# A change to a kernel

A Trainium2 kernel in raw Bass. Each change is traced through the code before it is run; then its result is given, and at the end why.

## The inputs

From the reference program:

~~~python
D_MODEL = 1024
BATCH = 1
SEQ = 256
DEPTH = 1
D_MIX = D_MODEL
HEAD_DIM = 64
D_ATTN = D_MIX // 2
D_CONV = D_MIX - D_ATTN
N_HEADS = D_ATTN // HEAD_DIM
N_KV = 2
HPG = N_HEADS // N_KV
KV_DIM = N_KV * HEAD_DIM
N_MIX_GROUPS = D_MIX // HEAD_DIM
CONV_WIDTH = 3
CMP_LEN = 32
CMP_STRIDE = 16
CMP_HIDDEN = 256
SLC_LEN = 64
N_SELECT = 16
WINDOW = 512
Q_BLOCK = 128
N_BUCKETS = 32
MAX_DISTANCE = 128
N_GROUPS = 8
EXPERTS_PER_GROUP = 8
N_EXPERTS = N_GROUPS * EXPERTS_PER_GROUP
TOP_K = 2
D_EXPERT = D_MODEL // 2
MOE_BLOCK = 128
FORCED_SCORE = 1e4
EPS = 1e-6
N_IN = D_ATTN + 6 * KV_DIM + 3 * N_HEADS + 3 * D_CONV
DEPTH_2 = 2
GRID_W = 64
CTX_LEN = 256
FOURIER_HEADS = 4
FOURIER_HEAD_DIM = D_MODEL // 8
FOURIER_WIDTH = FOURIER_HEADS * FOURIER_HEAD_DIM
N_Q_HEADS = (D_MODEL // 2) // HEAD_DIM
N_KV_HEADS = 2
GQA_GROUP = N_Q_HEADS // N_KV_HEADS
ATTN_WIDTH = N_Q_HEADS * HEAD_DIM
KV_WIDTH = N_KV_HEADS * HEAD_DIM
Q_END = FOURIER_WIDTH + ATTN_WIDTH
WINDOW_2 = 128
def setup_inputs(seed=0):
    out = dict(first_inputs(seed))
    for name, value in second_inputs(seed + 1).items():
        if name != "x":
            out[name + "_2"] = value
    return out
def setup_inputs(seed=0):
    import zlib
    import numpy as np
    out = dict(_drawn_inputs(seed))
    spreads = {}
    factors = {'b_ada': 3.81,
     'norm1_w': 5.698,
     'q_norm_w': 8.0,
     'k_norm_w': 8.0,
     'cmp_pos_k': 8.0,
     'cmp_pos_v': 3.447,
     'out_norm_w': 7.807,
     'norm2_w': 8.0,
     'b_group': 8.0,
     'b_expert': 8.0,
     'ctx_2': 3.863,
     'norm_mix_g_2': 10.471,
     'norm_ffn_g_2': 9.528,
     'attn_sink_2': 8.0,
     'ada_b_2': 2.675,
     'pool_scale_2': 5.573}
    for name, (base, spread) in spreads.items():
        noise = np.random.default_rng([zlib.crc32(name.encode()), seed]).standard_normal(out[name].shape)
        drawn = base * np.exp(spread * noise) if base else spread * noise
        out[name] = jnp.asarray(drawn.astype(out[name].dtype))
    for name, factor in factors.items():
        out[name] = (out[name] * factor).astype(out[name].dtype)
    return out
~~~

## The kernel

This version passes the check below. Parts that the changes do not touch are left out, as marked.

~~~python
import math
from contextlib import ExitStack
import numpy as np
import concourse.bass as bass
from concourse import mybir
F32 = mybir.dt.float32
F32R = mybir.dt.float32r
I32 = mybir.dt.int32
ACT = mybir.ActivationFunctionType
ALU = mybir.AluOpType
AX = mybir.AxisListType
P = 128
T = 256
NT = T // P
D = 1024
KD = D // P
HD = 64
NH = 8
NKV = 2
PAIRS = NH // NKV
EPS = 1e-6
NEG = -1.0e30
SCALE = HD ** -0.5
# ... lines 24 to 55 left out
for _n, _w in [("ident", 128), ("tri", 128), ("ones", 128), ("bd", 128), ("sel", 512), ("iota", SLOTS), ("rev", 8),
# ... lines 57 to 78 left out
MIX_CUTS = (0, 512, 1024, 1280)
class Chain:
    def __init__(self, eng, sem):
        self.eng, self.sem, self.n, self.i = eng, sem, 0, None
    def __call__(self, ins):
        ins.then_inc(self.sem, 1)
        self.n += 1
        at = self.n if self.i is None else self.i * self.per + (self.before + self.n)
        self.eng.wait_ge(self.sem, at)
    def enter(self, i, per):
        self.before, self.n, self.i, self.per = self.n, 0, i, per
# ... lines 90 to 92 left out
def build(nc, A, out):
    with ExitStack() as ctx:
# ... lines 95 to 106 left out
        sem = lambda n: ctx.enter_context(nc.semaphore(n))
        modcol = sb("modcol", [P, 3, 32])
        cw2 = sb("cw2", [P, 2, 2, HD])
# ... lines 110 to 118 left out
        x = sb("x", [P, NT, D])
        xn = sb("xn", [P, NT, D])
        hT = sb("hT", [P, KD, T])
        mixT = sb("mixT", [P, KD, T])
        gB = sb("gB", [P, D])
# ... lines 124 to 128 left out
        ringR, hTR, mixTR, arenaR = (parts(*a) for a in (
            ("ring", [P, NS, CHUNK]), ("hT", [P, KD * T]), ("mixT", [P, KD * T]), ("arena", [P, ARENA])))
        ps = ctx.enter_context(nc.psum_tensor("ps", [P, 8, 512], F32))
# ... lines 132 to 148 left out
        ident, ones, tri = C("ident"), C("ones"), C("tri")
# ... lines 150 to 198 left out
        XeT = mixT[:, :, 0:P]
        gsil = take(FE)
        hexp = gsil
        SGT = prod[:, 0:T]
        heT = prod[:, T:T + FE].rearrange("p (f s) -> p f s", f=FE // P)
        Ye = take(D)
        wrA = Ye[:, 256:256 + KD * 72].rearrange("p (k n) -> p k n", k=KD)
        before8 = prod[:, 384:448].rearrange("p (i j) -> p i j", i=8)
        above, equal = (prod[:, n:n + 128].rearrange("p (t i j) -> p t i j", t=NT, i=8) for n in (128, 256))
        assert at[0] <= 5120
        side = (arena[:, 5120:5120 + CHUNK], modrow[:, 512:512 + CHUNK])
        rk = hTf
        at[0] = 5120
        conb = take(NCONB)
        at[0] = 5120 + CHUNK
        ctx_in = take(NT * D).rearrange("p (t d) -> p t d", t=NT)
        at[0] = 0
        u2 = take(1024).rearrange("p (t n) -> p t n", t=NT)
        T1 = take(2048).rearrange("p (h c n) -> p h c n", h=4, c=2)
        q2 = take(1024).rearrange("p (t n) -> p t n", t=NT)
# ... lines 219 to 225 stand in the diff
        PT2 = xnf.rearrange("p (a n) -> p a n", a=4)
        ctxT = ctx_in.rearrange("p t d -> p (t d)").rearrange("p (k t) -> p k t", k=KD)
        sinkB = small[:, 186:194]
        nM2, s1, s2, se = (small[:, 196 + 4 * n:200 + 4 * n] for n in range(4))
        M3 = small[:, 136:184].rearrange("p (i t h m) -> p i t h m", i=PAIRS, t=NT, h=2)
        cexc, cssc = small[:, 216:218], small[:, 218:220]
        AcolC, BcolC = small[:, 220:228], small[:, 228:236]
        warm = small[:, 236:237]
        rs1 = small[:, 240:244]
        gs = arena[:, 0:1024].rearrange("p (b n) -> p b n", b=4)
        hid = arena[:, 1024:2048].rearrange("p (b n) -> p b n", b=4)
        gL = arenaR[:, 1024:2048].rearrange("p (b n) -> p b n", b=4)
        gH = arenaR[:, 2048:3072].rearrange("p (b n) -> p b n", b=4)
        hH, hL = mixTR, hTR
        rowB = arena[:, 3072:3072 + D]
        poolw = arena[:, 4096:4096 + 2048].rearrange("p (k n) -> p k n", k=KD)
        slot = lambda n, r=ring: r[:, (RMO + n) % NS, :]
        w13, w13L = ((slot(2, r), slot(0, r)) for r in (ring, ringR))
        w13H = (slot(-2, ringR), slot(-1, ringR))
        w2, w2L = ((slot(3, r)[:, 0:2 * D], slot(1, r)[:, 0:2 * D]) for r in (ring, ringR))
        w2H = (slot(3, ringR)[:, 2 * D:4 * D], slot(1, ringR)[:, 2 * D:4 * D])
        def CB(n):
            return conb[:, CONB[n][0]:CONB[n][1]]
        loaded = [sem(f"ring_loaded{s}") for s in range(NS)]
        ring_used = sem("ring_used")
        con_in, x_in, bias_in, bias2_in, tab_in, misc_in, btab_out, out_done = map(
            sem, ["con_in", "x_in", "bias_in", "bias2_in", "tab_in", "misc_in", "btab_out", "out_done"])
        zeroed, cond_ready = sem("zeroed"), sem("cond_ready")
        chainD, chainD2, chainA = sem("chain_dve"), sem("chain_dve2"), sem("chain_act")
        ada_ev, col_tr, col_ev = map(sem, ["ada_ev", "col_tr", "col_ev"])
        nrm_sq, nrm_xn, nrm_tr, nrm_hT = map(sem, ["nrm_sq", "nrm_xn", "nrm_tr", "nrm_hT"])
        x_new, mod_ready = sem("x_new"), sem("mod_ready")
        y_first = sem("y_first")
        win_act, win_dve, q_first = map(sem, ["win_act", "win_dve", "q_first"])
        cv_sq, cv_sum, cv_sd, cv_y, cv_mix = map(sem, ["cv_sq", "cv_sum", "cv_sd", "cv_y", "cv_mix"])
        blk_ready, hid_act, hidT_tr, hidT_ev, kc_mm, kc_n, kc_tr, kc_ready = map(
            sem, ["blk_ready", "hid_act", "hidT_tr", "hidT_ev", "kc_mm", "kc_n", "kc_tr",
                  "kc_ready"])
        tabr_mm, tabr_ev = sem("tabr_mm"), sem("tabr_ev")
        head_ss, head_sd, k_n, k_tr, k_ready = map(sem, ["head_ss", "head_sd", "k_n", "k_tr", "k_ready"])
        q_normed = sem("q_normed")
        a_qn, a_qtr, a_qT, a_s, a_w, a_M, a_E, a_T, a_Ps, a_Pw, a_O, a_done = map(
            sem, ["a_qn", "a_qtr", "a_qT", "a_s", "a_w", "a_M", "a_E", "a_T", "a_Ps", "a_Pw", "a_O", "a_done"])
        at_n, at_tr, at_mix = map(sem, ["at_n", "at_tr", "at_mix"])
        g_mm, g_ev = sem("g_mm"), sem("g_ev")
        lg_mm, lg_gx, lg_ex, lg_mask, lg_rank, xT_tr, xT_ev, ov_ready = map(
            sem, ["lg_mm", "lg_gx", "lg_ex", "lg_mask", "lg_rank", "xT_tr", "xT_ev", "ov_ready"])
        block2_in, context_in, row_in = sem("block2_in"), sem("context_in"), sem("row_in")
        cx_mod, cx_sd, cx_tr, cx_T = map(sem, ["cx_mod", "cx_sd", "cx_tr", "cx_T"])
        side_in = [sem(f"side_in{n}") for n in range(2)]
# ... lines 276 to 283 stand in the diff
        pool_in = sem("pool_in")
        p_tr, p_T, p_y = sem("p_tr"), sem("p_T"), sem("p_y")
        class Signals:
            def __init__(self, name):
                (self.sel, self.tok, self.tokT, self.silu, self.hid, self.tr, self.trT, self.yc, self.out) = (
                    sem(f"{name}_{n}") for n in ("sel", "tok", "tokT", "silu", "hid", "tr", "trT", "yc", "out"))
            def units(self, eng, i, n):
                if i is None:
                    aside = sum(u < n for u in SIDE)
                    if aside:
                        eng.wait_ge(side_used, aside)
                    eng.wait_ge(self.used, NS + RE + n - aside)
                else:
                    eng.wait_ge(self.used, i * UNITS + (self.before + n))
            def th(self, i, per=1, n=1, ahead=0):
                from_0 = ahead + (1 if i is not None and self.used is ring_used else 0)
                return per * from_0 + n if i is None else i * per + (per * from_0 + n)
        first, later = Signals("first"), Signals("later")
        ov_loaded = [sem(f"ov_loaded{s}") for s in range(NS)]
        ov_used = sem("ov_used")
        first.loaded, first.used, first.before = loaded, ring_used, NS + RE + UNITS - 2
        later.loaded, later.used, later.before = ov_loaded, ov_used, NS
# ... lines 306 to 315 left out
        def _(sp):
# ... lines 317 to 323 left out
            front = {n: (A["w_ada"][c], CHUNK) for c, n in enumerate(RA)}
            front.update({n: span(A["w_in"], IN_CUTS[c], IN_CUTS[c + 1]) for c, n in enumerate(RW)})
# ... lines 326 to 332 left out
            for n in range(UNITS):
                src = A[("w1", "w3", "w2")[n // 4]][0:1, n % 4].rearrange("q p n -> p (q n)")
                if n == SIDE[0]:
                    sp.wait_ge(a_done, PAIRS)
                    sp.dma_start(side[0], src).then_inc(side_in[0], 16)
                elif n == SIDE[1]:
# ... lines 339 to 342 left out
                    sp.dma_start(rk, span(A["mix_in"], MIX_CUTS[2], MIX_CUTS[3])[0]).then_inc(context_in, 16)
# ... lines 344 to 370 left out
            load(RM, *span(A["mix_in"], MIX_CUTS[2], MIX_CUTS[3]))
            load(RM + 1, *span(A["mix_in"], MIX_CUTS[1], MIX_CUTS[2]))
            load(RM + 3, A["ada_w_2"][12], CHUNK)
            load(RM + 4, *span(A["mix_in"], MIX_CUTS[0], MIX_CUTS[1]))
# ... lines 375 to 378 left out
            for c in range(2):
                load(RMO + c, A["mix_out"][c], CHUNK)
# ... lines 381 to 404 left out
            for n, (t, a) in enumerate(((0, 0), (0, 512), (1, 0), (1, 512))):
# ... lines 406 to 417 left out
        def _(act):
# ... lines 419 to 428 left out
            def norm(u, ready):
# ... lines 430 to 432 left out
                for t in range(NT):
                    act.wait_ge(*ready(t))
                    link(nc.scalar.activation(xn[:, t, :], x[:, t, :], ACT.Square, accum_out=ss[:, t:t + 1]))
                    nc.scalar.activation(sd2[:, t:t + 1], ss[:, t:t + 1], ACT.Sqrt, scale=1.0 / D, bias=epsc
# ... lines 437 to 476 left out
            nc.scalar.activation(sd24[0:NC, 0:2], SS[0:NC, 0:2], ACT.Sqrt, scale=1.0 / HD,
# ... lines 478 to 485 left out
            nc.scalar.activation(sq, ps[:, 0:2, :].rearrange("p b n -> p (b n)"), ACT.Sqrt, scale=1.0 / HD,
                                 bias=epsc).then_inc(cv_sd, 1)
            act.wait_ge(head_ss, 2)
            nc.scalar.activation(sd24[:, 16:24], SS[:, 16:24], ACT.Sqrt, scale=1.0 / HD, bias=epsc).then_inc(head_sd, 1)
            for t in range(NT):
# ... lines 491 to 496 left out
                nc.scalar.activation(sd24[:, 8 * t:8 * t + 8], SS[:, 8 * t:8 * t + 8], ACT.Sqrt, scale=1.0 / HD,
                                     bias=epsc).then_inc(head_sd, 1)
            for f in range(4):
                last = nc.scalar.activation(mixT[:, 4 + f, :], cT[:, f, :], ACT.Copy, scale=V("outn")[:, 4 + f:5 + f])
            last.then_inc(cv_sd, 1)
            q5 = q.rearrange("p t (h i d) -> p t h i d", h=2, d=HD)
# ... lines 503 to 516 left out
            for u in range(PAIRS):
                if u + 1 < PAIRS:
                    queries(u + 1)
                for b in range(2):
                    act.wait_ge(a_M, 2 * u + b + 1)
                    for h in range(2):
                        for ii, (lo, hi) in enumerate([(0, 256), (256, 384)]):
                            last = nc.scalar.activation(L[:, 2 * b + h, lo:hi], L[:, 2 * b + h, lo:hi], ACT.Exp,
                                                        bias=nM[:, h, 1 + b, ii:ii + 1], accum_out=SM[:, h, 1 + b, ii:ii + 1])
                    if b == 0:
                        for h in range(2):
                            for ii, lo in enumerate([C1, C0]):
# ... lines 529 to 533 left out
            act.wait_ge(a_done, PAIRS)
            act.dma_start(ctx_in, A["ctx"].rearrange("(t p) d -> p t d", p=P)).then_inc(context_in, 16)
            act.wait_ge(head_ss, 5)
            nc.scalar.activation(sd24[:, 0:16], SS[:, 0:16], ACT.Sqrt, scale=1.0 / HD, bias=epsc).then_inc(head_sd, 1)
# ... lines 538 to 546 left out
            nc.scalar.activation(cexc, cssc, ACT.Sqrt, scale=1.0 / D, bias=epsc).then_inc(cx_sd, 1)
            nc.scalar.activation(warm, epsc, ACT.Sqrt)
            for t in range(NT):
                act.wait_ge(x_new, t + 1)
                link(nc.scalar.activation(xn[:, t, :], x[:, t, :], ACT.Square, accum_out=ss[:, t:t + 1]))
                nc.scalar.activation(sd2[:, t:t + 1], ss[:, t:t + 1], ACT.Sqrt, scale=1.0 / D, bias=epsc
# ... lines 553 to 577 left out
            nc.scalar.activation(kvc.rearrange("p t n -> p (t n)"), ps[:, 1, :], ACT.Copy).then_inc(cx_T, 1)
# ... lines 579 to 592 left out
            for t in range(NT):
                act.wait_ge(first.out, NT * (E // QD - 1) + t + 1)
                link(nc.scalar.activation(xn[:, t, :], y[:, t, :], ACT.Square, accum_out=ss[:, t:t + 1]))
                nc.scalar.activation(sd2[:, t:t + 1], ss[:, t:t + 1], ACT.Sqrt, scale=1.0 / D, bias=epsc
# ... lines 597 to 602 left out
            nc.scalar.activation(kv2.rearrange("p t n -> p (t n)"), ps[:, 0, :], ACT.Copy).then_inc(m_ev, 1)
            done(act, RM + 1)
            nc.scalar.activation(q2.rearrange("p t n -> p (t n)"), flat(6, 8), ACT.Copy).then_inc(m_ev, 1)
            q52 = q2.rearrange("p t (h i d) -> p t h i d", h=2, d=HD)
            def queries2(u):
                if u:
                    act.wait_ge(b_qtr, u)
                nc.scalar.activation(qn2, q52[:, :, :, u:u + 1, :].rearrange("p t h i d -> p t h (i d)"), ACT.Copy,
                                     scale=SCALE).then_inc(b_qn, 1)
            def exponentials2(n):
                u, t = n // 2, n % 2
                act.wait_ge(b_M, n + 1)
                for h in range(2):
                    a = 2 * t + h
                    nc.scalar.activation(L2[:, a, 0:256], L2[:, a, 0:256], ACT.Exp, bias=nM2[:, a:a + 1],
                                         accum_out=s1[:, a:a + 1])
# ... lines 619 to 621 left out
                last.then_inc(b_E, 1)
            def copied2(n):
                act.wait_ge(b_T, n + 1)
                nc.scalar.activation(PT2[:, 2 * (n % 2), :], ps[:, 2 * (n % 2), :], ACT.Copy).then_inc(b_Pa, 1)
# ... lines 626 to 628 left out
            def mixed(h):
                act.wait_ge(f_y, h + 1)
                nc.scalar.activation(mixT[:, h, :], ps[:, 6, 0:T], ACT.Copy).then_inc(f_yev, 1)
# ... lines 632 to 698 left out
        def _(dve):
# ... lines 700 to 725 left out
            def norm(u):
                for t in range(NT):
                    dve.wait_ge(nrm_sq, NT * u + t + 1)
                    link(nc.vector.reciprocal(rstd[:, t:t + 1], sd2[:, t:t + 1]))
# ... lines 730 to 767 left out
            for v in range(2):
                pos = V("posk" if v == 0 else "posv")
                for g in range(2):
                    for half in range(2):
                        src = kvT2[:, v, g, 16 * half:16 * half + 240].rearrange("p (n m) -> p m n", m=16)[:, 0:16:2, :]
                        last = tt(blk[:, v, 8 * half:8 * half + 8, g, :], src,
                                  pos[:, 8 * half:8 * half + 8].unsqueeze(2).to_broadcast([P, 8, NC]), ALU.add)
            last.then_inc(blk_ready, 1)
            def head_squares(n, kk):
# ... lines 777 to 779 left out
                link(nc.vector.tensor_reduce(SS[:, 16 + 4 * n:20 + 4 * n], s4.rearrange("p (h d) -> p h d", d=HD), AX.X,
# ... lines 781 to 786 left out
            link(tt(tab[:, :, 0:256], tab[:, :, 0:256], C("cmask").unsqueeze(1).to_broadcast([P, NH, 256]), ALU.add))
# ... lines 788 to 803 left out
            link(nc.vector.reciprocal(sd24[0:NC, 2:4], sd24[0:NC, 0:2]))
            tt(kcn[0:NC, :].rearrange("p (g d) -> p g d", g=2), kcn[0:NC, :].rearrange("p (g d) -> p g d", g=2),
               sd24[0:NC, 2:4].unsqueeze(2).to_broadcast([NC, 2, HD]), ALU.mult).then_inc(kc_n, 1)
# ... lines 807 to 829 left out
            link(nc.vector.reciprocal(RS[:, 16:24], sd24[:, 16:24]))
            for n, kk in enumerate((ksv, kwg)):
                for t in range(NT):
                    k3 = kk[:, t, 0:P].rearrange("p (g d) -> p g d", g=2)
                    r = RS[:, 16 + 4 * n + 2 * t:18 + 4 * n + 2 * t].unsqueeze(2).to_broadcast([P, 2, HD])
                    last = tt(k3, k3, r, ALU.mult)
            last.then_inc(k_n, 1)
            qs = xnf[:, 1024:1536].rearrange("p (h d) -> p h d", d=HD)
            for t in range(NT):
                qt = q[:, t, :].rearrange("p (h d) -> p h d", d=HD)
                h8 = slice(8 * t, 8 * t + 8)
# ... lines 841 to 844 left out
                link(nc.vector.reciprocal(RS[:, h8], sd24[:, h8]))
                last = tt(qt, qt, RS[:, h8].unsqueeze(2).to_broadcast([P, 8, HD]), ALU.mult)
# ... lines 847 to 852 left out
            def conv_norm(a, b):
                return nc.vector.reciprocal(sq[:, a * T:b * T], sq[:, a * T:b * T])
# ... lines 855 to 878 left out
            def probabilities(u):
# ... lines 880 to 884 left out
                link(nc.vector.reciprocal(CO, CO))
                dve.wait_ge(win_act, 7)
                link(tt(COf, COf, G4[:, :, u, :], ALU.mult))
            def combined(u):
                dve.wait_ge(a_O, u + 1)
                link(tt(Ot.rearrange("p h b j d -> p h (b j) d"), ps[:, 6:8, 0:384].rearrange("p h (c d) -> p h c d", d=HD),
                        COf.unsqueeze(3).to_broadcast([P, 2, 6, HD]), ALU.mult))
# ... lines 892 to 906 left out
            tt(mixT[:, 4:8, :], mixT[:, 4:8, :], sq.rearrange("p (f t) -> p f t", f=4), ALU.mult).then_inc(cv_mix, 1)
# ... lines 908 to 920 left out
            dve.wait_ge(a_done, PAIRS)
            at3 = attn.rearrange("p j h d -> p (j h) d")
            sqa = zone[:, 0:1024].rearrange("p (h d) -> p h d", d=HD)
# ... lines 924 to 926 left out
            link(nc.vector.reciprocal(RS[:, 0:16], sd24[:, 0:16]))
            tt(at3, at3, RS[:, 0:16].unsqueeze(2).to_broadcast([P, 16, HD]), ALU.mult).then_inc(at_n, 1)
            dve.wait_ge(at_tr, 1)
            for j in range(4):
                last = ts(mixT[:, j, :], ps[:, 2 + j // 2, (j % 2) * T:(j % 2 + 1) * T], V("outn")[:, j:j + 1], None, ALU.mult)
# ... lines 932 to 937 left out
            tt(wrA, wr[:, :, :], Acol.unsqueeze(2).to_broadcast([P, KD, 72]), ALU.mult).then_inc(at_mix, 1)
            link(tt(before8, C("iota")[:, 0:8].unsqueeze(2).to_broadcast([P, 8, 8]),
                    C("iota")[:, 0:8].unsqueeze(1).to_broadcast([P, 8, 8]), ALU.is_gt))
# ... lines 941 to 943 left out
            link(nc.vector.reciprocal(cexc, cexc))
# ... lines 945 to 949 left out
            for c in range(2):
                half = slice(c * 512, (c + 1) * 512)
# ... lines 952 to 963 left out
            for b, ready in enumerate(((xT_tr, 3), (nrm_tr, 2))):
# ... lines 965 to 968 left out
            b2 = lambda ap: ap.unsqueeze(2).to_broadcast([P, NT, 8])
# ... lines 970 to 972 left out
            rev = C("rev").unsqueeze(1).to_broadcast([P, NT, 8])
# ... lines 974 to 983 left out
            link(tt(pv, lg[:, :, 8:72].rearrange("p t (g e) -> p t e g", g=8),
                    onehot_g.unsqueeze(2).to_broadcast([P, NT, 8, 8]), ALU.mult))
            link(nc.vector.tensor_reduce(ein, pv, AX.X, ALU.add))
            own = ein.unsqueeze(3).to_broadcast([P, NT, 8, 8])
            other = ein.unsqueeze(2).to_broadcast([P, NT, 8, 8])
            tt(above, other, own, ALU.is_gt)
            link(tt(equal, other, own, ALU.is_equal))
            link(tt(equal, equal, before8.unsqueeze(1).to_broadcast([P, NT, 8, 8]), ALU.mult))
# ... lines 992 to 995 left out
            tt(mt, onehot_g.unsqueeze(3).to_broadcast([P, NT, 8, 8]), o2.unsqueeze(2).to_broadcast([P, NT, 8, 8]),
# ... lines 997 to 1008 left out
            per_slot = lambda ap, cols: ap[:, :, cols].unsqueeze(3).to_broadcast([P, NT, QD, SLOTS])
            def select(S, cols):
                iota = C("iota")[:, 0:SLOTS].unsqueeze(1).to_broadcast([P, QD, SLOTS])
# ... lines 1012 to 1027 left out
            def expert_quad(S, i, cols, more):
# ... lines 1029 to 1033 left out
                dve.wait_ge(S.tr, S.th(i))
# ... lines 1035 to 1042 left out
            select(first, slice(0, QD))
# ... lines 1044 to 1046 left out
            link(nc.vector.reciprocal(gp, gsum))
            dve.wait_ge(lg_ex, 2)
            link(ts(w1c, rr, 1.0, None, ALU.add))
            link(nc.vector.reciprocal(w1c, w1c))
# ... lines 1051 to 1057 left out
            link(tt(gat[:, :, 0:E].rearrange("p t (g e) -> p t g e", g=8),
                    onehot_g.unsqueeze(3).to_broadcast([P, NT, 8, 8]), o1.unsqueeze(2).to_broadcast([P, NT, 8, 8]),
                    ALU.mult))
            weigh(first, slice(0, QD), 1)
            dve.wait_ge(g_ev, 2)
            expert_quad(first, None, slice(QD, 2 * QD), True)
# ... lines 1064 to 1076 left out
            rb = lambda ap: ap.unsqueeze(1).to_broadcast([P, NOV, E])
# ... lines 1078 to 1089 left out
            for n, index in enumerate(("eq", "eu")):
# ... lines 1091 to 1096 left out
            expert_quad(first, E // QD - 2, slice(E, E + QD), False)
# ... lines 1098 to 1114 left out
            def residual_ffn(l):
# ... lines 1116 to 1118 left out
                for t, cols, ready in ((0, slice(0, D), (f_out, out0)), (1, slice(0, 512), (y_first, 3 + l)),
                                       (1, slice(512, D), (f_out, out1))):
# ... lines 1121 to 1123 left out
                    if cols.stop == D:
                        last.then_inc(x_new, 1)
            def residual(b0, n, order, ready):
                dve.wait_ge(g_ev, n)
                for t, c in order:
                    ready(t, c)
                    cols = slice(c * 512, (c + 1) * 512)
# ... lines 1131 to 1135 left out
            for t in range(NT):
                dve.wait_ge(nrm_sq, 2 * NT + t + 1)
                link(nc.vector.reciprocal(rstd[:, t:t + 1], sd2[:, t:t + 1]))
# ... lines 1139 to 1144 left out
            def rope(v, heads, sig):
# ... lines 1146 to 1148 left out
                m = [xnf[:, n * 512:n * 512 + w].rearrange("p (t h f) -> p t h f", t=NT, h=heads) for n in range(4)]
                cs = [CB(n).rearrange("p (t f) -> p t f", t=NT).unsqueeze(2).to_broadcast([P, NT, heads, 32])
                      for n in ("rcos", "rsin")]
                for n, (a, b) in enumerate(((x1, 0), (x2, 1), (x1, 1), (x2, 0))):
                    for t in range(NT):
                        last = tt(m[n][:, t], a[:, t], cs[b][:, t], ALU.mult)
                link(last)
                for t in range(NT):
                    tt(x1[:, t], m[0][:, t], m[1][:, t], ALU.subtract)
                    last = tt(x2[:, t], m[2][:, t], m[3][:, t], ALU.add)
                last.then_inc(sig, 1)
            dve.wait_ge(m_ev, 1)
            dve.wait_ge(block2_in, 32)
            rope(kv2[:, :, 0:P], NKV, rope_k)
            split_w(RM + 4, 512)
            dve.wait_ge(m_ev, 2)
            dve.wait_ge(rope_k, 1)
            rope(q2, NH, rope_q)
# ... lines 1167 to 1173 stand in the diff
            def logits2(n):
                u, t = n // 2, n % 2
                a = slice(2 * t, 2 * t + 2)
                dve.wait_ge(b_s, n + 1)
                link(tt(L2[:, a, 0:256], ps[:, a, 0:256],
                        CB("wmask").rearrange("p (t n) -> p t n", t=NT)[:, t:t + 1, :].to_broadcast([P, 2, 256]), ALU.add))
                nc.vector.tensor_reduce(M3[:, u, t, :, 1], ps[:, a, 256:512], AX.X, ALU.max)
                link(nc.vector.tensor_reduce(M3[:, u, t, :, 0], L2[:, a, 0:256], AX.X, ALU.max))
                nc.vector.tensor_reduce(nM2[:, a], M3[:, u, t, :, :], AX.X, ALU.max, negate=True).then_inc(b_M, 1)
            def probabilities2(n):
                a = slice(2 * (n % 2), 2 * (n % 2) + 2)
                dve.wait_ge(b_T, n + 1)
                nc.vector.tensor_copy(PT2[:, 2 * (n % 2) + 1, :], ps[:, 2 * (n % 2) + 1, :]).then_inc(b_Pd, 1)
# ... lines 1187 to 1198 stand in the diff
                    dve.wait_ge(bias2_in, 48)
                m = modrow[:, 3072 + r * 512:3072 + (r + 1) * 512]
                tt(m, ps[:, 5, :], m, ALU.add).then_inc(ada_ev, 1)
            turned2(0)
            logits2(0)
            logits2(1)
            turned2(1)
            for n in range(8):
                probabilities2(n)
                if n < 6:
                    logits2(n + 2)
                if n in (1, 4, 7):
                    ada_third(n // 3)
                if n in (1, 3):
# ... lines 1213 to 1221 stand in the diff
                q = lambda v, n: v[:, n * 1024:(n + 1) * 1024]
                if 0 in quarters:
                    dve.wait_ge(w13_in[s], at if i is None else i * 16 + at)
                    for n in range(4):
                        last = high(q(w13H[s], n), q(w13[s], n))
                    link(last)
                for n in quarters:
                    last = low(q(w13L[s], n), q(w13[s], n), q(w13H[s], n))
                if 3 in quarters:
                    last.then_inc(w13_split, 1)
            def split2_high(g, i):
                s, at = g % 2, 16 * (g // 2 + 1)
                dve.wait_ge(w2_in[s], at if i is None else i * 16 + at)
                link(high(w2H[s], w2[s]))
            def split2_low(g):
                low(w2L[g % 2], w2[g % 2], w2H[g % 2]).then_inc(w2_split, 1)
            done(dve, RMO - 2)
            split13(0, None, range(4))
# ... lines 1240 to 1296 left out
            for t in range(NT):
                dve.wait_ge(nrm_sq, NT * 6 + t + 1)
                link(nc.vector.reciprocal(rstd[:, t:t + 1], sd2[:, t:t + 1]))
                for cols in (slice(0, 512), slice(512, D)):
# ... lines 1301 to 1303 left out
        def _(pe):
            mm, tr = nc.tensor.matmul, nc.tensor.transpose
# ... lines 1306 to 1317 left out
            def columns(l, a, b, bank):
                for n, c in enumerate(ADA_COLS[a:b]):
                    last = tr(ps[:, bank + n // 4, (n % 4) * P:(n % 4 + 1) * P],
                              modrow[:, l * 1536 + c * P:l * 1536 + (c + 1) * P], ident)
# ... lines 1322 to 1329 left out
            def busy(bank, n):
                for _ in range(n):
                    mm(ps[:, bank, 0:256], ident, C("sel")[:, 0:256], start=True, stop=True)
            def norm_tr(u, b0):
                for t in range(NT):
                    pe.wait_ge(nrm_xn, NT * u + t + 1)
                    for k in range(KD):
                        last = tr(ps[:, b0 + k // 2, (k % 2) * T + t * P:(k % 2) * T + (t + 1) * P],
                                  xn[:, t, k * P:(k + 1) * P], ident)
# ... lines 1339 to 1341 left out
            for h in range(NH):
                mm(ps[:, h, 0:384], relb[:, h:h + 1].to_broadcast([NB, P]), oh[:, :], start=True, stop=True
# ... lines 1344 to 1356 left out
            def product(o, h, w, h_first, split, w_low_first=False):
                for n, (a, b) in enumerate(((0, 0), (0, 1), (1, 0)) if w_low_first else ((0, 0), (1, 0), (0, 1))):
# ... lines 1359 to 1367 left out
            def tokens(n, w, cols, banks, split, first=None, parts=None):
# ... lines 1369 to 1371 left out
                c = slice(cols, cols + banks[0].shape[1])
                for t in range(NT):
                    q = slice(t * P, (t + 1) * P)
# ... lines 1375 to 1379 left out
            def features(n, w, tiles, b0, split, w_low_first=False):
                arrived(n + 1)
                wH, wL = parts_of(n, w)
                for f in range(tiles):
                    c = slice(f * P, (f + 1) * P)
# ... lines 1385 to 1416 left out
            for v in range(2):
                for p0 in ((0,) if v == 0 else (0, 32)):
                    for g in range(2):
                        for j in range(2):
                            last = mm(ps[p0:p0 + NC, 7, v * P + g * HD:v * P + (g + 1) * HD],
# ... lines 1422 to 1427 left out
            tr(ps[:, 7, 256:256 + NC], kcn[0:NC, :], ident[0:NC, 0:NC]).then_inc(kc_tr, 1)
# ... lines 1429 to 1443 left out
            for n, kk in enumerate((ksv, kwg)):
                for t in range(NT):
                    last = tr(ps[:, 2, n * T + t * P:n * T + (t + 1) * P], kk[:, t, 0:P], ident)
# ... lines 1447 to 1450 left out
            def queries(u):
                pe.wait_ge(a_qn, u + 1)
                for t in range(NT):
                    last = tr(ps[:, 1, 256 + t * P:256 + (t + 1) * P], qn[:, t, :, :].rearrange("p h d -> p (h d)"), ident)
                last.then_inc(a_qtr, 1)
            def scores(u):
                pe.wait_ge(a_qT, u + 1)
                for b, (kT, b0) in enumerate(((kTs, 2), (kTw, 4))):
# ... lines 1459 to 1462 left out
                    for h in range(2):
                        r = slice(64 * h, 64 * h + 64)
# ... lines 1465 to 1470 left out
            def transposes(u, b):
                pe.wait_ge(a_E, 2 * u + b + 1)
                for h in range(2):
                    for c in range(3):
                        last = tr(ps[:, 2 + 2 * b + h, c * P:(c + 1) * P], L[:, 2 * b + h, c * P:(c + 1) * P], ident)
                    if b == 0:
                        last = tr(ps[0:47, 2 + h, 384:512], L[:, h, C1:C1 + 47], ident)
                last.then_inc(a_T, 1)
            def values(u):
# ... lines 1480 to 1483 left out
                for h in range(2):
                    o = lambda b, ii: ps[:, 6 + h, (2 * b + ii) * HD:(2 * b + ii + 1) * HD]
                    for ii in range(2):
                        mm(o(0, ii), PTs[0:47, h, 384:512], vc[0:47, ii, h, :], start=True, stop=True)
                    for b, (PT, kv) in enumerate(((PTs, ksv), (PTw, kwg))):
                        vv = [kv[:, t, P + h * HD:P + (h + 1) * HD] for t in range(NT)]
                        mm(o(1 + b, 0), PT[:, h, 0:P], vv[0], start=True, stop=False)
                        mm(o(1 + b, 0), PT[:, h, P:2 * P], vv[1], start=False, stop=True)
                        last = mm(o(1 + b, 1), PT[:, h, 2 * P:3 * P], vv[0], start=True, stop=True)
# ... lines 1493 to 1500 left out
            for u, (a, b, c) in enumerate((((2,), (), (3,)), ((4,), (5,), (6,)), ((7,), (8,), (9,)), ((10,), (11,), ()))):
# ... lines 1502 to 1512 left out
                if u + 1 < PAIRS:
# ... lines 1514 to 1516 left out
            values(PAIRS - 1)
# ... lines 1518 to 1520 left out
            def project_out(n0, src, b0, ks, first, tiles=(0, 1), parts=(0, 1), mark=False):
                for c in parts:
                    arrived(n0 + c)
                    w = ring_view(n0 + c, KD)
                    for t in tiles:
                        for n, k in enumerate(ks):
# ... lines 1527 to 1533 left out
            project_out(RO, mixT, 4, range(4, KD), True, (0,))
            pe.wait_ge(a_done, PAIRS)
# ... lines 1536 to 1538 left out
            for j in range(4):
                for t in range(NT):
                    last = tr(ps[:, 2 + j // 2, (j % 2) * T + t * P:(j % 2) * T + (t + 1) * P],
                              a2[:, 1 - t, j * P:(j + 1) * P], ident)
            last.then_inc(at_tr, 1)
            project_out(RO, mixT, 4, range(4, KD), True, (1,))
            pe.wait_ge(at_mix, 1)
            project_out(RO, mixT, 4, range(4), False, parts=(0,))
            pe.wait_ge(mod_ready, 2)
            pe.wait_ge(misc_in, 64)
            for k in range(KD):
                mm(ps[:, 0, 144:216], Bcol[:, k:k + 1].to_broadcast([P, P]), wr[:, k, :], start=(k == 0), stop=(k == KD - 1))
            project_out(RO, mixT, 4, range(4), False, parts=(1,), mark=True)
            def turned_x(t, b, bank):
                for k in range(4):
                    last = tr(ps[:, bank, k * P:(k + 1) * P], x[:, t, (4 * b + k) * P:(4 * b + k + 1) * P], ident)
# ... lines 1555 to 1593 left out
            def expert_quad(S, i, more):
# ... lines 1595 to 1614 left out
                rows = [slice(u * SLOTS, (u + 1) * SLOTS) for u in range(QD)]
                if S is later:
                    gather(S, i, 0)
                for j in range(2):
# ... lines 1619 to 1627 left out
                    if j == 0:
                        pe.wait_ge(S.sel, S.th(i, 2, 2))
                        for t in range(NT):
                            tr(ps[:, 2, t * P:(t + 1) * P], SG[:, t, :], ident)
                if S is first and not more:
                    for t in range(NT):
                        for m in range(2):
                            mm(ps[:, 4 + 2 * t + m, :], ident, x[:, t, m * 512:(m + 1) * 512], start=False, stop=True,
                               skip_group_check=True)
                pe.wait_ge(S.hid, S.th(i))
                for f in range(FE // P):
                    last = tr(ps[:, 3, f * P:(f + 1) * P], hexp[:, f * P:(f + 1) * P], ident)
                last.then_inc(S.tr, 1)
# ... lines 1641 to 1660 left out
            for k in range(KD):
                for t in range(NT):
                    last = tr(ps[:, k // 2, (k % 2) * T + t * P:(k % 2) * T + (t + 1) * P],
                              ctx_in[:, t, k * P:(k + 1) * P], ident)
# ... lines 1665 to 1691 left out
            tokens(RM, 256, 0, [ps[:, 0, t * 256:(t + 1) * 256] for t in range(NT)], low_parts(2, 7), parts=kvw
                   ).then_inc(ring_used, 1)
            pe.wait_ge(x_new, 2 * NT)
            tokens(RM + 1, 512, 0, [ps[:, 6 + t, :] for t in range(NT)], low_parts(2, 8)).then_inc(ring_used, 3)
            pe.wait_ge(rope_k, 1)
            for n, kk in enumerate((kv2, kvc)):
                for t in range(NT):
                    last = tr(ps[:, 1, n * T + t * P:n * T + (t + 1) * P], kk[:, t, 0:P], ident)
            last.then_inc(kt2_tr, 1)
            tokens(RM + 4, 512, 0, [ps[:, 2 + t, :] for t in range(NT)], low_parts(2, 9)).then_inc(ring_used, 2)
            def queries2(u):
                pe.wait_ge(b_qn, u + 1)
                for t in range(NT):
                    last = tr(ps[:, 7, t * P:(t + 1) * P], qn2[:, t, :, :].rearrange("p h d -> p (h d)"), ident)
                last.then_inc(b_qtr, 1)
            def scores2(n):
                u, t = n // 2, n % 2
                pe.wait_ge(b_qT, u + 1)
# ... lines 1710 to 1719 stand in the diff
                for h in range(2):
                    a = 2 * (n % 2) + h
                    for k in range(4):
                        last = tr(ps[:, a, k * P:(k + 1) * P], L2[:, a, k * P:(k + 1) * P], ident)
                last.then_inc(b_T, 1)
# ... lines 1725 to 1739 stand in the diff
                for c, n in enumerate(("cosn", "sinn")):
                    F = CB(n).rearrange("p (t n) -> p t n", t=NT)
                    for t in range(NT):
                        last = mm(ps[:, 6, c * T:(c + 1) * T], u2[:, t, h * P:(h + 1) * P], F[:, t, :], start=(t == 0),
                                  stop=(t == NT - 1))
                last.then_inc(f_T1, 1)
            def mixed(h):
                pe.wait_ge(f_T1ev, 4)
                if h:
                    pe.wait_ge(f_yev, h)
                for c, n in enumerate(("cosd", "nsind")):
                    last = mm(ps[:, 6, 0:T], CB(n), T1[:, h, c, :], start=(c == 0), stop=(c == 1))
                last.then_inc(f_y, 1)
            def ada(n):
                if n in (4, 8):
                    pe.wait_ge(ada_ev, 5 + n // 4)
                ada_chunk(RL1 + n, 5, n % 4, 1)
            pe.wait_ge(block2_in, 32)
# ... lines 1758 to 1762 left out
            scores2(1)
            queries2(1)
            spectrum(0)
            spectrum(1)
            gap = {0: (lambda: ada(2), lambda: spectrum(2)), 1: (lambda: ada(3), lambda: spectrum(3)),
                   2: (lambda: ada(4), lambda: ada(5)), 3: (lambda: mixed(0), lambda: ada(6)),
                   4: (lambda: ada(7), lambda: mixed(1)), 5: (lambda: ada(8), lambda: (ada(9), mixed(2))),
                   6: (lambda: ada(10), lambda: mixed(3)), 7: (lambda: ada(11), lambda: None)}
            for n in range(8):
                transposes2(n)
                gap[n][0]()
                if n < 6:
                    scores2(n + 2)
                values2(n)
                if n in (1, 3):
                    queries2(n // 2 + 2)
                gap[n][1]()
            pe.wait_ge(ada_ev, 8)
# ... lines 1781 to 1798 stand in the diff
                s = g % 2
                at = lambda per, v: v if i is None else i * per + v
                wH, wL = (r(v[s]).rearrange("p (k n) -> p k n", k=KD) for v in (w13H, w13L))
                pe.wait_ge(w13_split, at(2, g + 1))
                for f in range(2):
                    b = 2 * s + f
                    for j in range(2):
                        col = slice(j * FCH + f * P, j * FCH + (f + 1) * P)
                        o = ps[:, b, j * T:(j + 1) * T]
                        for k in range(KD):
                            mm(o, wH[:, k, col], hh[:, k, :], start=(k == 0), stop=False)
                            mm(o, wL[:, k, col], hh[:, k, :], start=False, stop=False)
                        if i is None and c == 0 and f == 0 and j == 0:
                            pe.wait_ge(h_split, 2 * l + 6)
                        for k in range(KD):
                            last = mm(o, wH[:, k, col], hl[:, k, :], start=False, stop=(k == KD - 1))
                    last.then_inc(f_h, 1)
                vH, vL = (r(v[s]).rearrange("p (k n) -> p k n", k=2) for v in (w2H, w2L))
                pe.wait_ge(w2_split, at(2, g + 1))
                def down(f, t, m):
                    b = 2 * s + f
                    o = ps[:, 4 + 2 * t + m, :]
                    tk, col = slice(t * P, (t + 1) * P), slice(m * 512, (m + 1) * 512)
# ... lines 1822 to 1859 left out
            for t, (a, b) in enumerate(((0, P + reach), (P - reach, T))):
# ... lines 1861 to 1892 left out
def constants():
# ... lines 1894 to 1896 left out
    def put(into, where, n, v):
        a, b = where[n]
        into[:, a:b] = np.asarray(v, f).reshape(P, b - a)
    put(con, CON, "ident", np.eye(P))
# ... lines 1901 to 1914 left out
    tiled = lambda m: m.reshape(NT, P, -1).transpose(1, 0, 2)
# ... lines 1916 to 1921 left out
    for g, w in enumerate((2, 4, 8, 16)):
# ... lines 1923 to 1926 left out
    put(conb, CONB, "pool", tiled(pool.reshape(T, 4 * T)))
    row, col = (n // 64).astype(f), (n % 64).astype(f)
    inv = (f(10000.0) ** (-np.arange(16, dtype=f) / f(16))).astype(f)
    ang = np.concatenate([row[:, None] * inv, col[:, None] * inv], 1).astype(f)
# ... lines 1931 to 1936 left out
def kernel(**inputs):
    import concourse.bacc as _bacc
    from concourse.bass_utils import run_bass_kernel_spmd as _run
    a = {k: np.asarray(v) for k, v in inputs.items()}
    col = lambda v: np.reshape(v, (-1, P)).T
    con, conb, oh = constants()
    kn = a["k_norm_w"][0]
    vec = np.concatenate([
        col(a["norm1_w"]), col(a["norm2_w"]), col(a["out_norm_w"]), col(a["norm_mix_g_2"]), col(a["norm_ffn_g_2"]),
        col(a["pool_scale_2"]), col(a["c"]), col(a["c_2"]), col(a["c_ctx_2"]),
        col(np.concatenate([a["q_norm_w"][0]] * 2)), col(np.concatenate([kn, kn], 1)), col(a["cmp_pos_k"]),
        col(a["cmp_pos_v"]), col(a["conv_w"])], 1)
    def by_row(w, cuts=None):
        cuts = cuts or (0, w.shape[-1])
        parts = [w[..., a:b].reshape(*w.shape[:-2], -1, P, b - a).swapaxes(-3, -2).reshape(*w.shape[:-2], P, -1)
                 for a, b in zip(cuts[:-1], cuts[1:])]
        return np.concatenate(parts, -1)
    def by_column(w, n):
# ... lines 1955 to 1960 stand in the diff
        "adab": biases.reshape(3, 12, 4, P).transpose(0, 2, 1, 3).reshape(3, 4, 1536),
        "w_ada": by_column(a["w_ada"][0], 512), "ada_w_2": by_column(a["ada_w_2"], 512).reshape(24, P, CHUNK),
        "w_in": by_row(a["w_in"][0], IN_CUTS), "cmp_k_w1": by_row(a["cmp_k_w1"][0]), "cmp_v_w1": by_row(a["cmp_v_w1"][0]),
        "cmp_k_w2": by_row(a["cmp_k_w2"][0]), "cmp_v_w2": by_row(a["cmp_v_w2"][0]), "w_out": by_column(a["w_out"][0], 512),
# ... lines 1965 to 1971 stand in the diff
        "f2": by_row(a["ffn_w2_2"].reshape(2, NF, FCH, D)),
        "final_g": a["final_g_2"], "pscale": a["pool_scale_2"][0],
    }
    arrays = {k: np.ascontiguousarray(v) for k, v in arrays.items()}
    nc = _bacc.Bacc("TRN2", target_bir_lowering=False, num_devices=1)
    A = {k: nc.dram_tensor(f"in_{k}", v.shape, F32, kind="ExternalInput").ap() for k, v in arrays.items()}
    out = nc.dram_tensor("out", (1, T, D), F32, kind="ExternalOutput").ap()
    build(nc, A, out)
    r = _run(nc, [{f"in_{k}": v for k, v in arrays.items()}], core_ids=[0])
    return r.results[0]["out"]
~~~

## The check

Each version is built for the chip and then run in the instruction-level simulator with its race detector on. The run must end, and the outputs must be finite and agree with the reference within bounds. A version can fail by a data race, a semaphore race, a deadlock, NaN or inf, wrong values, a read of memory that it has not written, or a refusal by the build. The simulator fills memory that was never written with NaN and refuses most reads of bytes that still belong to an earlier tile.

## Change 1, to the kernel above

~~~diff
--- before.py
+++ after.py
@@ -219,7 +219,6 @@
         kv2 = take(512).rearrange("p (t n) -> p t n", t=NT)
         kvc = wr.rearrange("p k n -> p (k n)")[:, 0:512].rearrange("p (t n) -> p t n", t=NT)
         assert at[0] <= 5200
-        attn2 = q2.rearrange("p t (h d) -> p t h d", d=HD)
         kT2, kcT2, qT2 = gB[:, 0:256], gB[:, 256:512], gB[:, 512:768]
         qn2 = gB[:, 768:1024].rearrange("p (t h d) -> p t h d", t=2, h=2)
         L2 = ctx_in.rearrange("p t d -> p (t d)").rearrange("p (a n) -> p a n", a=4)
@@ -276,8 +275,8 @@
         side_used = sem("side_used")
         m_ev, rope_q, rope_k, kt2_tr, kt2_ev, f_T1, f_T1ev, f_y, f_yev = map(
             sem, ["m_ev", "rope_q", "rope_k", "kt2_tr", "kt2_ev", "f_T1", "f_T1ev", "f_y", "f_yev"])
-        b_qn, b_qtr, b_qT, b_s, b_M, b_E, b_T, b_Pa, b_Pd, b_O, b_done, at2_tr, at2_mix = map(
-            sem, ["b_qn", "b_qtr", "b_qT", "b_s", "b_M", "b_E", "b_T", "b_Pa", "b_Pd", "b_O", "b_done", "at2_tr", "at2_mix"])
+        b_qn, b_qtr, b_qT, b_s, b_M, b_E, b_T, b_Pa, b_Pd, b_R, b_O, b_done = map(
+            sem, ["b_qn", "b_qtr", "b_qT", "b_s", "b_M", "b_E", "b_T", "b_Pa", "b_Pd", "b_R", "b_O", "b_done"])
         f_h, f_s, f_g, f_out, h_split, w_low, w13_split, w2_split = map(
             sem, ["f_h", "f_s", "f_g", "f_out", "h_split", "w_low", "w13_split", "w2_split"])
         w13_in, w2_in = ([sem(f"{n}_in{s}") for s in range(2)] for n in ("w13", "w2"))
@@ -1167,7 +1166,6 @@
             dve.wait_ge(kt2_tr, 1)
             nc.vector.tensor_copy(gB[:, 0:512], ps[:, 1, :]).then_inc(kt2_ev, 1)
             dve.wait_ge(rope_q, 1)
-            at5 = attn2.rearrange("p t (h i) d -> p t h i d", h=2)
             def turned2(u):
                 dve.wait_ge(b_qtr, u + 1)
                 nc.vector.tensor_copy(qT2, ps[:, 7, 0:T]).then_inc(b_qT, 1)
@@ -1187,12 +1185,13 @@
                 dve.wait_ge(b_E, n + 1)
                 link(tt(s1[:, a], s1[:, a], s2[:, a], ALU.add))
                 link(tt(s1[:, a], s1[:, a], se[:, a], ALU.add))
-                link(nc.vector.reciprocal(rs1[:, a], s1[:, a]))
+                nc.vector.reciprocal(rs1[:, a], s1[:, a]).then_inc(b_R, 1)
             def combined2(n):
                 u, t = n // 2, n % 2
                 dve.wait_ge(b_O, n + 1)
-                tt(at5[:, t, :, u, :], ps[:, 4, t * P:(t + 1) * P].rearrange("p (h d) -> p h d", h=2),
-                   rs1[:, 2 * t:2 * t + 2].unsqueeze(2).to_broadcast([P, 2, HD]), ALU.mult).then_inc(b_done, 1)
+                link(nc.vector.tensor_copy(kv2[:, t, 0:P], ps[:, 4, T + t * P:T + (t + 1) * P]))
+                tt(mixT[:, 4 + u, t * P:(t + 1) * P], ps[:, 4, t * P:(t + 1) * P], kv2[:, t, 0:P], ALU.mult
+                   ).then_inc(b_done, 1)
             def ada_third(r):
                 done(dve, RL1 + 4 * r + 3)
                 if r == 0:
@@ -1213,9 +1212,6 @@
                     turned2(n // 2 + 2)
                 combined2(n)
             columns(2, 0, 8, 2, 4)
-            dve.wait_ge(at2_tr, 1)
-            nc.vector.tensor_copy(mixT[:, 4:8, :].rearrange("p k t -> p (k t)"),
-                                  ps[:, 0:2, :].rearrange("p b n -> p (b n)")).then_inc(at2_mix, 1)
             modulation(modcol[:, 1, 16:32], V("nffn0"))
             def split13(g, i, quarters):
                 s, at = g % 2, 16 * (g // 2 + 1)
@@ -1710,10 +1706,11 @@
                 if n > 1:
                     pe.wait_ge(b_Pa, n - 1)
                     pe.wait_ge(b_Pd, n - 1)
-                for h in range(2):
-                    r = slice(64 * h, 64 * h + 64)
-                    mm(ps[:, 2 * t + h, 0:256], qT2[r, t * P:(t + 1) * P], kT2[r, :], start=True, stop=True)
-                    last = mm(ps[:, 2 * t + h, 256:512], qT2[r, t * P:(t + 1) * P], kcT2[r, :], start=True, stop=True)
+                for c, keys in enumerate((kT2, kcT2)):
+                    for h in range(2):
+                        r = slice(64 * h, 64 * h + 64)
+                        last = mm(ps[:, 2 * t + h, c * T:(c + 1) * T], qT2[r, t * P:(t + 1) * P], keys[r, :], start=True,
+                                  stop=True)
                 last.then_inc(b_s, 1)
             def transposes2(n):
                 pe.wait_ge(b_E, n + 1)
@@ -1725,15 +1722,17 @@
             def values2(n):
                 pe.wait_ge(b_Pa, n + 1)
                 pe.wait_ge(b_Pd, n + 1)
-                if n:
-                    pe.wait_ge(b_done, n)
-                for h in range(2):
-                    a = 2 * (n % 2) + h
-                    for k in range(4):
+                t = n % 2
+                if n > 1:
+                    pe.wait_ge(b_done, n - 1)
+                for k in range(4):
+                    for h in range(2):
                         vv = (kv2, kvc)[k // 2][:, k % 2, P + h * HD:P + (h + 1) * HD]
-                        last = mm(ps[:, 4, a * HD:(a + 1) * HD], PT2[:, a, k * P:(k + 1) * P], vv, start=(k == 0),
-                                  stop=(k == 3))
-                last.then_inc(b_O, 1)
+                        mm(ps[h * HD:(h + 1) * HD, 4, t * P:(t + 1) * P], vv, PT2[:, 2 * t + h, k * P:(k + 1) * P],
+                           start=(k == 0), stop=(k == 3))
+                pe.wait_ge(b_R, n + 1)
+                mm(ps[:, 4, T + t * P:T + (t + 1) * P], rs1[:, 2 * t:2 * t + 2].unsqueeze(2).to_broadcast([P, 2, HD]), ident,
+                   start=True, stop=True).then_inc(b_O, 1)
             def spectrum(h):
                 if h:
                     pe.wait_ge(f_T1ev, h)
@@ -1781,18 +1780,11 @@
             pe.wait_ge(f_yev, 4)
             project_out(RMO, mixT, 4, range(4), True, (1,))
             columns(2, 0, 8, 2)
-            pe.wait_ge(b_done, 8)
-            af = attn2.rearrange("p t h d -> p t (h d)")
-            for j in range(4):
-                for t in range(NT):
-                    last = tr(ps[:, j // 2, (j % 2) * T + t * P:(j % 2) * T + (t + 1) * P],
-                              af[:, t, j * P:(j + 1) * P], ident)
-            last.then_inc(at2_tr, 1)
             project_out(RMO, mixT, 4, range(4), True, (0,))
             pe.wait_ge(col_ev, 4)
             pe.wait_ge(g_ev, 1)
             gate_row(1, 4, 2)
-            pe.wait_ge(at2_mix, 1)
+            pe.wait_ge(b_done, 8)
             project_out(RMO, mixT, 4, range(4, KD), False, mark=True)
             def ffn_step(l, c, i=None):
                 g = NF * l + c
@@ -1955,6 +1947,8 @@
         return by_row(np.moveaxis(w.reshape(*w.shape[:-1], -1, n), -2, -3))
     def by_quad(w):
         return by_row(w).reshape(E // QD, QD, P, 4, CHUNK // 4).transpose(0, 3, 2, 1, 4).reshape(E // QD, 4, P, CHUNK)
+    paired = a["mix_out_w_2"][0, 512:].reshape(2, PAIRS, HD, D).swapaxes(0, 1).reshape(512, D)
+    mix_out = np.concatenate([a["mix_out_w_2"][0, :512], paired])
     biases = np.stack([a["b_ada"][0], a["ada_b_2"][0], a["ada_b_2"][1]])
     arrays = {
         "con": con, "conb": conb, "oh": oh, "vec": vec, "x": a["x"][0], "ctx": a["ctx_2"][0],
@@ -1965,7 +1959,7 @@
         "rel_bias": a["rel_bias"], "wr": by_row(np.concatenate([a["w_group"][0], a["w_expert"][0]], 1)),
         "br": np.concatenate([a["b_group"][0], a["b_expert"][0]]),
         "w1": by_quad(a["w1"][0]), "w3": by_quad(a["w3"][0]), "w2": by_quad(a["w2"][0]),
-        "mix_in": by_row(a["mix_in_w_2"][0], MIX_CUTS), "mix_out": by_column(a["mix_out_w_2"][0], 512),
+        "mix_in": by_row(a["mix_in_w_2"][0], MIX_CUTS), "mix_out": by_column(mix_out, 512),
         "sink": a["attn_sink_2"][0], "pool_w": by_row(a["pool_w_2"][0].reshape(D, 256)),
         "f13": by_row(np.concatenate([np.moveaxis(a[n].reshape(2, D, NF, FCH), 2, 1)
                                       for n in ("ffn_w1_2", "ffn_w3_2")], -1)),
~~~

### Trace

1. The hunks, in order.
 - `attn2` (a view of `q2`) is dropped.
 - Semaphores `at2_tr` and `at2_mix` go; `b_R` arrives.
 - `at5` is dropped on the vector queue.
 - `probabilities2` ends with `reciprocal(rs1...)` incrementing `b_R` instead of a link.
 - `combined2` copies bank 4 columns 256.. into `kv2[:, t, 0:P]`, then multiplies bank 4 columns 0.. into `mixT[:, 4 + u, ...]`.
 - The `at2_tr` wait and the copy into `mixT[:, 4:8, :]` go.
 - `scores2` changes its loop order.
 - `values2` writes a transposed result at `ps[h*HD:(h+1)*HD, 4, ...]`, waits for `b_done` n-1 rather than n, and adds a `b_R` wait and an `ident` matmul.
 - On the tensor queue's tail the `b_done` 8 wait and the transposes go; `b_done` 8 now stands before the last `project_out`.
 - On the host, `paired` permutes the rows of `mix_out`.

2. Do the shapes and values of `values2` agree? For t=0, h=1, the stationary `vv` is [128 keys, 64] and the moving `PT2` chunk is [128 keys, 128 queries]. The output is [64, 128] at partitions 64..127, columns 0..127. The `ident` matmul has stationary `rs1[:, 2t:2t+2]` broadcast to 128 columns, so output row m, column q is rs1 of query q for head m//64, in columns 256..383. The product is the normalised attention, already transposed. The shapes agree.

3. Do the interleaved groups clear each other's bits in bank 4? With k outer and h inner, h=0 starts on partitions 0..63 and h=1 on 64..127. The Trainium skill (PSUM) puts the zero region at the bank times the quadrants written, so quadrants 0-1 and 2-3 are independent. The `ident` matmul starts only after both groups have stopped. It clears bits, not data, so the values in columns 0..255 remain.

4. Is the row order right? `q52` splits heads as (h i), so pair u holds heads u and 4+u. Chunk 4+u has partition h*64+d. `paired` reshapes to (2, PAIRS, HD, D) and swaps the first two axes, giving row order (u, h, d). These match.

5. Are the new operands in `combined2` legal and free? The copy reads PSUM and writes SBUF; the multiply has one PSUM input and one SBUF input. `kv2[:, t, 0:P]` held keys, last read by the tensor transposes that signal `kt2_tr`, and the vector queue waits `kt2_tr` before any of this. Values sit in columns P.. and stay intact. The link orders the copy before the multiply. `mixT` chunks 4..7 are now written from n=0. The tensor queue's projections through RM+4 are issued before `values2(0)`, and matmuls complete in program order. `b_O` 1 therefore covers the printed earlier tensor reads.

6. Is `rs1` safe? Trip n=0 writes columns 0:2 and sets `b_R` 1; `values2(0)` waits for 1. The next write of columns 0:2 is in `probabilities2(2)`, behind `combined2(0)`, which waited `b_O` 1, set by the very matmul that reads `rs1`. At n=7 `b_R` reaches 8 and the wait is for 8. No cycle appears: `probabilities2(n)` needs `b_T` and `b_E`, neither of which needs `values2(n)`.

7. Does the looser `b_done` wait let `values2(n)` write bank 4 while `combined2(n-1)` reads it? At n=1 there is no `b_done` wait at all. `values2(1)` does wait `b_Pd` 2, incremented by the copy in `probabilities2(1)`. On the vector queue that copy follows `combined2(0)`. The skill states that the vector queue is strict FIFO and that an op starts after the earlier pipe drains, so `b_Pd` 2 implies `combined2(0)` has finished. At n=7, `b_Pd` 8 covers `combined2(6)` likewise. The loop is covered by `b_Pd`, not by `b_done`.

8. `scores2` merely reorders four matmuls. For each h, the c=1 group starts after the c=0 group in that bank has stopped, on other columns. All bits that matter belong to finished groups.

9. The removed block after the loop carried `pe.wait_ge(b_done, 8)`. What did it guard? It stood before `project_out(RMO, mixT, 4, range(4), True, (0,))`. With base bank 4 and two token tiles by two column halves, the output occupies banks 4 to 7; tile 0 includes bank 4. The `(1,)` call, placed after waits that free bank 5 (`ada_ev` 8) and bank 6 (`f_yev` 4), takes the other tile. Bank 4 is what `combined2(7)` reads: columns 128..255 and 384..511.

10. Does another wait on the tensor queue cover `combined2(7)`? The last steps after `values2(7)` are `gap[7][1]` (nothing), `ada_ev` 8, `f_yev` 4, `project_out(... (1,))`, `columns(2, 0, 8, 2)`, then `project_out(... (0,))`.
 - `ada_ev` 8: `ada(4)` and `ada(8)` wait for 6 and 7, so the three calls of `ada_third` give 6, 7 and 8. In trip n=7 the vector queue runs `probabilities2(7)`, `ada_third(2)`, then `combined2(7)`. The increment to 8 comes before the reads of bank 4.
 - `f_yev` 4 comes from the scalar queue's copies of bank 6 and says nothing about `combined2(7)`.
 - `b_Pd` 8 and `b_R` 8 come from `probabilities2(7)`, also earlier.
 - Among these last steps, `col_ev` 4 and `g_ev` 1 are waited only after the `(0,)` projection.
 - `b_done` 8 now comes after `gate_row`, too late for it.

11. Follow it. `values2(7)` raises `b_O` to 8. The vector queue may then start the copy of bank 4 columns 384..511 and the multiply. The tensor queue goes on, with no printed wait on either, to matmuls with `start=True` over bank 4, columns 0..511. These overwrite the bytes being read, and they also touch the same bank and quadrants, which the skill calls a collision. The `(1,)` projection and the `columns` transposes give time in practice, but elapsed time is not an ordering. Lines inside `columns` and `project_out` are partly left out; the printed ones show no wait on `b_done`.

12. Weighing: the arithmetic, the permutation, the semaphore counts and the loop's bank reuse close. The one open place is the tile-0 projection into bank 4, unordered with `combined2(7)`. A race detector that works from ordering would report it on every schedule, even where the values come out right. The forecast is a data race on PSUM bank 4 after the attention loop; the residual doubt is an unseen wait in the left-out helper lines.

Verdict before the run: it fails with a data race (chance of passing: 14 in 100).

### Result

The version was refused by the build.

~~~text
AssertionError: matmul: the stationary operand (lhsT) lowers to [[248, 128], [1, 2], [0, 64]], which must be a [K, M] pattern with exactly one free dimension (got 3 dims including the partition dim); slice or rearrange lhsT so its free dims merge (the compiler back end: "RHS AP can only have one free dimension")
  line 1973, in kernel: build(nc, A, out)
  line 1299, in build: @block.tensor
  line 1775, in _: values2(n)
  line 1734, in values2: mm(ps[:, 4, T + t * P:T + (t + 1) * P], rs1[:, 2 * t:2 * t + 2].unsqueeze(2).to_broadcast([P, 2, HD]), ident,
~~~

## Trying a fix

The message says the stationary operand of the last matmul in `values2` is [[248, 128], [1, 2], [0, 64]]: 128 partitions, two `rs1` columns at step 1, then 64 repeats at step 0. Element steps 1 and 0 cannot merge into one free dimension. The change set this off with `rs1[:, 2 * t:2 * t + 2].unsqueeze(2).to_broadcast([P, 2, HD])` as lhsT. A repair must give each head a one-dimensional stationary operand and keep the output layout: one `rs1` column repeated 64 times, written to that head's 64 partitions, with `b_O` raised only by the second matmul. The build stopped before step 11's fault could show: the tile-0 `project_out` restarts bank 4 with no printed wait for `combined2(7)`. Moving the `b_done` 8 wait ahead of it mends that too.

~~~diff
--- before.py
+++ after.py
@@ -1732,6 +1732,8 @@
                            start=(k == 0), stop=(k == 3))
                 pe.wait_ge(b_R, n + 1)
-                mm(ps[:, 4, T + t * P:T + (t + 1) * P], rs1[:, 2 * t:2 * t + 2].unsqueeze(2).to_broadcast([P, 2, HD]), ident,
-                   start=True, stop=True).then_inc(b_O, 1)
+                for h in range(2):
+                    last = mm(ps[h * HD:(h + 1) * HD, 4, T + t * P:T + (t + 1) * P],
+                              rs1[:, 2 * t + h:2 * t + h + 1].to_broadcast([P, HD]), ident, start=True, stop=True)
+                last.then_inc(b_O, 1)
             def spectrum(h):
                 if h:
@@ -1781,9 +1783,9 @@
             project_out(RMO, mixT, 4, range(4), True, (1,))
             columns(2, 0, 8, 2)
+            pe.wait_ge(b_done, 8)
             project_out(RMO, mixT, 4, range(4), True, (0,))
             pe.wait_ge(col_ev, 4)
             pe.wait_ge(g_ev, 1)
             gate_row(1, 4, 2)
-            pe.wait_ge(b_done, 8)
             project_out(RMO, mixT, 4, range(4, KD), False, mark=True)
             def ffn_step(l, c, i=None):
~~~

Each stationary operand becomes [128, 64] with one step-0 free dimension, the form the `relb` matmul already uses, and the two outputs fill the same 128 partitions. `b_O` still rises once per trip. The moved wait orders `combined2(7)` before bank 4 is restarted, and needs only `b_O` 8, already issued, so no cycle appears. The remaining risk is the interleaved groups, or an earlier reader of `mixT` in left-out lines; it is smaller than the case for passing. Chance of passing: 84 in 100.

The patched version passed the check.

The pass confirms that one column per head builds and gives right values; it was not run on a chip. The patch cures the fault. "A repair must give each head" is too strong: one materialised [P, 128] operand would also have one free dimension. The patch costs a second `rs1` matmul per trip. The moved wait is a separate repair that the build's message does not ask for; no run tested it alone.

## Why change 1 failed

The deciding rule comes from the builder's assertion: in a plain matmul (no DoubleRow `perf_mode`) a stationary operand has one free dimension, so its steps and counts have to merge into a single pair. Before the change the two-column broadcast of `rs1` was only a vector input, in the old `combined2`, where the build accepted it. `b_done` 8 then stood ahead of the tile-0 projection as well, guarding bank 4.

On a chip. The build refuses this version, so no program exists and nothing reaches a chip.

The trace in hindsight. Step 2 went wrong. It described the operand as "stationary `rs1[:, 2t:2t+2]` broadcast to 128 columns" and closed with "The shapes agree", checking the product's size and values but not the pattern as an operand. The printed stationary broadcasts, `relb[:, h:h + 1].to_broadcast([NB, P])` and `Bcol[:, k:k + 1].to_broadcast([P, P])`, each widen one column; that contrast was the clue. Step 12 then went wrong in calling the tile-0 projection "the one open place", and forecast a data race where the build refused the version.

Steps 9 to 11 named a second fault, the tile-0 projection into bank 4 unordered with `combined2(7)`. No run tried it: the build refused the change first, and the patched version has `pe.wait_ge(b_done, 8)` before that projection. The finding also rests on lines of `columns` and `project_out` that are left out, and holds only if they contain no wait that covers `combined2(7)`.

Step 7 rests the loop's reuse of bank 4 on `b_Pd`. Its closing sentence, "The loop is covered by `b_Pd`, not by `b_done`", is wrong for the columns. Trips n-1 and n use different columns of bank 4, and trip n reuses those of trip n-2, whose reads the wait for `b_done` n-1 covers. Only the sharing of the bank with `combined2(n-1)` is left to `b_Pd`. The patched version keeps the looser `b_done` wait and passed. The step states the drain rule without its limit: by the Trainium skill (VectorE), a Vector op that is not held starts before the earlier one has drained, so the drain alone does not prove that `combined2(0)` has finished.

To carry over. When a broadcast becomes the stationary operand of a matmul, write its pattern as step and count pairs and check that the free dimensions merge into one; those of a two-column broadcast, which a vector input accepts, do not.
